# Latent projection stage: new order of the products within a block, and the first block's latents loaded in two halves

A Trainium2 kernel in raw Bass, reviewed for correctness before it was run.

## The reference

~~~python
import jax, jax.numpy as jnp
from jax import lax
import numpy as np
D_MODEL = 1024
BATCH = 1
SEQ = 1024
DEPTH = 1
DEC_BATCH = 1
DEC_SEQ = 2048
PAST_LEN = 128
D_MIX = D_MODEL
D_ATT = D_MIX // 2
D_POOL = D_MIX - D_ATT
N_HEADS = 8
QK_NOPE = 64
QK_ROPE = 32
V_DIM = D_ATT // N_HEADS
Q_LORA = 384
KV_LORA = 256
ROPE_THETA = 10000.0
Q_BLOCK = 128
POOL_WINDOWS = (2, 4, 8, 16)
N_POOL_GROUPS = len(POOL_WINDOWS)
POOL_GROUP = D_POOL // N_POOL_GROUPS
N_EXPERTS = 16
CAPACITY_FACTOR = 2
EXPERT_FF = 1024
D_IN = Q_LORA + KV_LORA + QK_ROPE + D_POOL
N_MOD = 6
EPS = 1e-6
kernel_name = "hymba_mla_pool_ec_moe_adaln_encoder"
def rmsnorm(x, gain=None):
    x32 = x.astype(jnp.float32)
    y = (x32 * lax.rsqrt(jnp.mean(x32 * x32, axis=-1, keepdims=True) + EPS)).astype(x.dtype)
    return y if gain is None else y * gain
def rope_tables(s, dtype):
    inv = ROPE_THETA ** (-jnp.arange(0, QK_ROPE, 2, dtype=jnp.float32) / QK_ROPE)
    ang = jnp.arange(s, dtype=jnp.float32)[:, None] * inv[None, :]
    return jnp.cos(ang)[:, None, :].astype(dtype), jnp.sin(ang)[:, None, :].astype(dtype)
def apply_rope(x, cos, sin):
    x1, x2 = jnp.split(x, 2, axis=-1)
    return jnp.concatenate([x1 * cos - x2 * sin, x2 * cos + x1 * sin], axis=-1)
def latent_attention(c_q, c_kv, k_pe, q_norm_g, kv_norm_g, w_uq, w_ukv):
    b, s, _ = c_q.shape
    q = (rmsnorm(c_q, q_norm_g) @ w_uq).reshape(b, s, N_HEADS, QK_NOPE + QK_ROPE)
    kv = (rmsnorm(c_kv, kv_norm_g) @ w_ukv).reshape(b, s, N_HEADS, QK_NOPE + V_DIM)
    cos, sin = rope_tables(s, c_q.dtype)
    q = jnp.concatenate([q[..., :QK_NOPE], apply_rope(q[..., QK_NOPE:], cos, sin)], axis=-1)
    k_pe = apply_rope(k_pe[:, :, None, :], cos, sin)
    k = jnp.concatenate([kv[..., :QK_NOPE],
                         jnp.broadcast_to(k_pe, (b, s, N_HEADS, QK_ROPE))], axis=-1)
    v = kv[..., QK_NOPE:]
    scale = (QK_NOPE + QK_ROPE) ** -0.5
    n_blk = s // Q_BLOCK
    q_blocks = (q * scale).reshape(b, n_blk, Q_BLOCK, N_HEADS, QK_NOPE + QK_ROPE).transpose(1, 0, 2, 3, 4)
    def attend(qb):
        scores = jnp.einsum('bqhd,bkhd->bhqk', qb, k, preferred_element_type=jnp.float32)
        p = jax.nn.softmax(scores, axis=-1).astype(v.dtype)
        return jnp.einsum('bhqk,bkhd->bqhd', p, v)
    o = lax.map(attend, q_blocks)
    return o.transpose(1, 0, 2, 3, 4).reshape(b, s, N_HEADS * V_DIM)
def multiscale_pool(u, w_pool, pool_scale):
    b, s, _ = u.shape
    ug = u.reshape(b, s, N_POOL_GROUPS, POOL_GROUP)
    cs = jnp.pad(jnp.cumsum(ug.astype(jnp.float32), axis=1), ((0, 0), (1, 0), (0, 0), (0, 0)))
    t = jnp.arange(s)
    means = []
    for g, w in enumerate(POOL_WINDOWS):
        lo = jnp.clip(t - w // 2, 0, s)
        hi = jnp.clip(t + (w - w // 2), 0, s)
        cs_g = cs[:, :, g, :]
        count = (hi - lo).astype(jnp.float32)[None, :, None]
        means.append((cs_g[:, hi] - cs_g[:, lo]) / count)
    mean = jnp.stack(means, axis=2)
    d = (mean - ug.astype(jnp.float32)).astype(u.dtype)
    y = jnp.einsum('bsgc,gcd->bsgd', d, w_pool).reshape(b, s, D_POOL)
    return y * pool_scale
def expert_choice_ffn(h, w_router, w_gate, w_up, w_down):
    b, s, d = h.shape
    n = b * s
    cap = CAPACITY_FACTOR * n // N_EXPERTS
    xf = h.reshape(n, d)
    logits = jnp.einsum('nd,de->ne', xf, w_router, preferred_element_type=jnp.float32)
    aff = jax.nn.softmax(logits, axis=-1)
    gates, idx = lax.top_k(aff.T, cap)
    xe = xf[idx]
    a = jnp.einsum('ecd,edf->ecf', xe, w_gate)
    u = jnp.einsum('ecd,edf->ecf', xe, w_up)
    ye = jnp.einsum('ecf,efd->ecd', jax.nn.silu(a) * u, w_down) * gates[..., None].astype(h.dtype)
    out = jnp.zeros_like(xf).at[idx.reshape(-1)].add(ye.reshape(-1, d))
    return out.reshape(b, s, d)
def encoder_layer(x, c, w_ada, b_ada, w_in, q_norm_g, kv_norm_g, w_uq, w_ukv,
                  w_pool, pool_scale, w_out, w_router, w_gate, w_up, w_down):
    mod = jax.nn.silu(c) @ w_ada + b_ada
    sh1, sc1, g1, sh2, sc2, g2 = jnp.split(mod[:, None, :], N_MOD, axis=-1)
    h = rmsnorm(x) * (1 + sc1) + sh1
    z = h @ w_in
    c_q, c_kv, k_pe, u = jnp.split(z, [Q_LORA, Q_LORA + KV_LORA, Q_LORA + KV_LORA + QK_ROPE], axis=-1)
    att = latent_attention(c_q, c_kv, k_pe, q_norm_g, kv_norm_g, w_uq, w_ukv)
    pool = multiscale_pool(u, w_pool, pool_scale)
    x = x + g1 * (jnp.concatenate([att, pool], axis=-1) @ w_out)
    h = rmsnorm(x) * (1 + sc2) + sh2
    return x + g2 * expert_choice_ffn(h, w_router, w_gate, w_up, w_down)
def setup_inputs(seed: int = 0) -> dict:
    key = jax.random.key(seed)
    ks = jax.random.split(key, 20)
    f32 = jnp.float32
    L = DEPTH
    def nrm(k, shape, scale):
        return jax.random.normal(k, shape, f32) * scale
    mod_offset = jnp.array([0.0, 0.0, 1.0, 0.0, 0.0, 1.0], f32)[None, :, None]
    b_ada = (nrm(ks[5], (L, N_MOD, D_MODEL), 0.02) + mod_offset).reshape(L, N_MOD * D_MODEL)
    return {
        "x_prompt": nrm(ks[0], (BATCH, SEQ, D_MODEL), 1.0),
        "x_sample": nrm(ks[1], (DEC_BATCH, DEC_SEQ, D_MODEL), 1.0),
        "c_prompt": nrm(ks[2], (BATCH, D_MODEL), 1.0),
        "c_sample": nrm(ks[3], (DEC_BATCH, D_MODEL), 1.0),
        "w_ada": nrm(ks[4], (L, D_MODEL, N_MOD * D_MODEL), 0.1 * D_MODEL ** -0.5),
        "b_ada": b_ada,
        "w_in": nrm(ks[6], (L, D_MODEL, D_IN), D_MODEL ** -0.5),
        "q_norm_g": 1.0 + nrm(ks[7], (L, Q_LORA), 0.02),
        "kv_norm_g": 1.0 + nrm(ks[8], (L, KV_LORA), 0.02),
        "w_uq": nrm(ks[9], (L, Q_LORA, N_HEADS * (QK_NOPE + QK_ROPE)), Q_LORA ** -0.5),
        "w_ukv": nrm(ks[10], (L, KV_LORA, N_HEADS * (QK_NOPE + V_DIM)), KV_LORA ** -0.5),
        "w_pool": nrm(ks[11], (L, N_POOL_GROUPS, POOL_GROUP, POOL_GROUP), POOL_GROUP ** -0.5),
        "pool_scale": 1.0 + nrm(ks[12], (L, D_POOL), 0.1),
        "w_out": nrm(ks[13], (L, D_MIX, D_MODEL), D_MIX ** -0.5),
        "w_router": nrm(ks[14], (L, D_MODEL, N_EXPERTS), D_MODEL ** -0.5),
        "w_gate": nrm(ks[15], (L, N_EXPERTS, D_MODEL, EXPERT_FF), D_MODEL ** -0.5),
        "w_up": nrm(ks[16], (L, N_EXPERTS, D_MODEL, EXPERT_FF), D_MODEL ** -0.5),
        "w_down": nrm(ks[17], (L, N_EXPERTS, EXPERT_FF, D_MODEL), EXPERT_FF ** -0.5),
        "final_norm_g": 1.0 + nrm(ks[18], (D_MODEL,), 0.02),
    }
def reference(x_prompt, x_sample, c_prompt, c_sample, w_ada, b_ada, w_in, q_norm_g, kv_norm_g,
              w_uq, w_ukv, w_pool, pool_scale, w_out, w_router, w_gate, w_up, w_down, final_norm_g):
    def trunk(x, c):
        for l in range(DEPTH):
            x = encoder_layer(x, c, w_ada[l], b_ada[l], w_in[l], q_norm_g[l], kv_norm_g[l],
                              w_uq[l], w_ukv[l], w_pool[l], pool_scale[l], w_out[l],
                              w_router[l], w_gate[l], w_up[l], w_down[l])
        return rmsnorm(x, final_norm_g)
    y_prompt = trunk(x_prompt, c_prompt)
    y_sample = trunk(x_sample, c_sample)
    return (y_prompt, y_sample)
_drawn_inputs = setup_inputs
def setup_inputs(seed=0):
    import zlib
    import numpy as np
    out = dict(_drawn_inputs(seed))
    spreads = {}
    factors = {'q_norm_g': 8.0, 'kv_norm_g': 8.0, 'final_norm_g': 8.386, 'pool_scale': 5.114}
    for name, (base, spread) in spreads.items():
        noise = np.random.default_rng([zlib.crc32(name.encode()), seed]).standard_normal(out[name].shape)
        drawn = base * np.exp(spread * noise) if base else spread * noise
        out[name] = __import__('jax').numpy.asarray(drawn.astype(out[name].dtype))
    for name, factor in factors.items():
        out[name] = (out[name] * factor).astype(out[name].dtype)
    return out
~~~

## The kernel before

This version passed the check below.

Parts that the change does not touch are left out, as marked.

~~~python
from contextlib import ExitStack
import numpy as np
import concourse.bass as bass
from concourse import mybir
F32 = mybir.dt.float32
F32R = mybir.dt.float32r
BF16 = mybir.dt.bfloat16
I32 = mybir.dt.int32
ALU = mybir.AluOpType
ACT = mybir.ActivationFunctionType
AX = mybir.AxisListType.X
P = 128
BANK = 512
D = 1024
KD = D // P
SEQS = (1024, 2048)
STARTS = (0, 1024)
TOKENS = sum(SEQS)
TILES = TOKENS // P
TILE0 = (0, SEQS[0] // P)
QL, KVL, ROPE, DP = 384, 256, 32, 512
D_IN = QL + KVL + ROPE + DP
HEADS, NOPE, VD = 8, 64, 64
QK = NOPE + ROPE
KQ, KKV = QL // P, KVL // P
KC = KQ + KKV
E = 16
FF = 1024
KF = FF // P
CAPS = tuple(2 * s // E for s in SEQS)
CT = tuple(c // P for c in CAPS)
EPS = 1e-6
WINDOWS = (2, 4, 8, 16)
QUADS, QUAD = 4, 32
# ... lines 35 to 41 left out
class Pools:
# ... lines 43 to 46 left out
    def sb(self, name, shape, dt=F32):
        return self.ctx.enter_context(self.nc.sbuf_tensor(f"{self.stage}_{name}", shape, dt))
    def ps(self, name, shape=(P, BANK), dt=F32):
        return self.ctx.enter_context(self.nc.psum_tensor(f"{self.stage}_{name}", list(shape), dt))
    def sem(self, name):
        s = self.ctx.enter_context(self.nc.semaphore(f"{self.stage}_{name}"))
# ... lines 53 to 62 left out
def in_proj(nc, w, keep):
    TB = 2
    UG = DP // P // TB
    NB = TILES // TB
    T = TB * P
    RING = 5
    HALF = BANK // 2
    EARLY = [(part, c) for c in range(D // BANK) for part in range(2)]
    LATE = [(part, c) for part in range(2, 6) for c in range(D // HALF)]
    PAIRS = KD // 2
    LOADS = [("a", i) for i in range(2 * PAIRS)]
# ... lines 74 to 77 left out
    SPOT = {load: i for i, load in enumerate(LOADS)}
    with ExitStack() as ctx:
# ... lines 80 to 101 left out
        ut = m.sb("ut", [P, 2, UG, T])
        ct = m.sb("ct", [P, 2, 2, KC * P], F32R)
        krt = m.sb("krt", [ROPE, 2, 2, P], F32R)
        eps = m.sb("eps", [P, 1])
# ... lines 106 to 157 left out
        def _(sp):
            def load(b):
                g = group(b)
                row = b * T - STARTS[g]
# ... lines 162 to 185 left out
            for g, name in enumerate(("c_prompt", "c_sample")):
                sp.dma_start(cond[:, g, :], w[name][0].rearrange("(p k) -> p k", k=KD)).then_inc(cond_in, 16)
            load(0)
            sp.dma_start(keep["ident"][:, :], w["k_ident"]).then_inc(tabs_in, 16)
            sp.dma_start(bias[:, :], w["b_ada"][0].rearrange("(j p) -> j p", p=P)).then_inc(tabs_in, 16)
            sp.dma_start(quads[:, :], w["k_quads"]).then_inc(tabs_in, 16)
            for kind, i in LOADS[:len(EARLY) * PAIRS + KD]:
                load_raw(kind, i)
            load(1)
            sp.dma_start(rope[:], w["k_rope"].rearrange("t p a c -> p t a c")).then_inc(rope_loaded, 16)
            for n in range(TILES):
                b = n // TB
                if n % TB == 0 and b + 2 < NB:
                    sp.wait_ge(xt_ready, KD // 2 * (b + 1))
                    load(b + 2)
                if late_of(n + 1) is not None:
                    for i in range(2):
# ... lines 203 to 206 left out
                sp.wait_ge(ct_lo_done, n + 1)
                sp.dma_start(w["s_ct"][n].rearrange("p (l c) -> p l c", l=2),
                             ct[:, n % 2].bitcast(F32)).then_inc(ct_stored[n % 2], 16)
                sp.dma_start(w["s_kr"][:, :, n * P:(n + 1) * P].rearrange("l r t -> r l t"),
                             krt[:, n % 2].bitcast(F32)).then_inc(ct_stored[n % 2], 16)
# ... lines 212 to 224 left out
        def _(act):
# ... lines 226 to 274 left out
            def latent_high(n):
                act.wait_ge(ct_ready, n + 1)
                if n >= 2:
                    act.wait_ge(ct_stored[n % 2], 32 * (n // 2))
                nc.scalar.activation(ct[:, n % 2, 0, 0:BANK], c_ps[0][:, :], ACT.Copy).then_inc(ct_hi_done, 1)
                nc.scalar.activation(ct[:, n % 2, 0, BANK:], c_ps[1][:, 0:P], ACT.Copy).then_inc(ct_hi_done, 1)
                nc.scalar.activation(krt[:, n % 2, 0, :], c_ps[1][0:ROPE, P:2 * P], ACT.Copy).then_inc(ct_hi_done, 1)
            act.wait_ge(cond_in, 32)
# ... lines 283 to 310 left out
        def _(dve):
# ... lines 312 to 369 left out
            for b in range(NB):
                for j in range(TB):
# ... lines 372 to 383 left out
                    H = ROPE // 2
# ... lines 385 to 410 left out
                    dve.wait_ge(ct_hi_done, 3 * (n + 1))
                    hi, lo = (ct[:, n % 2, i, :] for i in range(2))
                    if d is not None:
                        part, c = LATE[d]
# ... lines 415 to 421 left out
        def _(pe):
# ... lines 423 to 463 left out
            pe.wait_ge(tabs_in, 48)
            nc.tensor.transpose(q_ps[:, 0:6 * KD], bias[:, :], keep["ident"][0:6 * KD, 0:6 * KD]).then_inc(bias_turned, 1)
            pe.wait_ge(silu_done, 1)
            pe.wait_ge(partials_cleared, 3)
            for half in range(2):
                for i in (2 * half, 2 * half + 1):
                    early(i)
                for i in (2 * half, 2 * half + 1):
                    if half:
                        pe.wait_ge(mod_done, i - 1)
                    join(i, c_ps[i % 2], BANK // P)
                for c in (2 * half, 2 * half + 1):
                    turn(0, c)
            for b in range(NB):
                for j in range(TB):
                    n = TB * b + j
                    if n:
                        pe.wait_ge(z_normed, 2 * n)
                        pe.wait_ge(roped, 2 * n)
                        pe.wait_ge(z_squared, 2 * n)
                    token = slice(j * P, (j + 1) * P)
                    if b + 1 < NB and n:
                        turn(b + 1, 2 * j)
                    parts = ((q_ps, 0, QL), (kv_ps, QL, KVL + ROPE))
                    for part, k in (((p, k) for k in range(KD) for p in parts) if n == 0 else
                                    ((p, k) for p in parts for k in range(KD))):
                        ps, c0, size = part
                        if j == 0 and c0 == 0 and k % 2 == 0:
                            pe.wait_ge(h_lo_done, KD // 2 * b + k // 2 + 1)
                        if n == 0 and c0 == 0:
                            pe.wait_ge(w_lo_done, k + 1)
                        mm = product(ps[:, 0:size], hh[:, b % 2, k, token], hl[:, b % 2, k, token],
                                     wh[:, k, c0:c0 + size], wl[:, k, c0:c0 + size], k)
                    mm.then_inc(z_ready, 1)
                    if b + 1 < NB and n:
                        turn(b + 1, 2 * j + 1)
                    d = late_of(n)
                    if d is not None:
                        pe.wait_ge(ct_lo_done, n)
                        late(d)
                    if n >= 2:
                        pe.wait_ge(u_copied, n - 1)
                    for i in range(UG):
                        c0 = QL + KVL + ROPE + (j * UG + i) * P
                        for k in range(KD):
                            mm = product(u_ps[n % 2][:, i * T:(i + 1) * T], wh[:, k, c0:c0 + P], wl[:, k, c0:c0 + P],
                                         hh[:, b % 2, k, :], hl[:, b % 2, k, :], k)
                    mm.then_inc(u_ready, 1)
                    if n == 0:
                        for c in range(2):
                            turn(1, c)
                    pe.wait_ge(z_normed, 2 * (n + 1))
                    if n:
                        pe.wait_ge(ct_lo_done, n)
                    if d is not None:
                        join(len(EARLY) + d, c_ps[1][:, HALF:], HALF // P)
                    for c in range(KC):
                        mm = nc.tensor.transpose(c_ps[c // 4][:, c % 4 * P:(c % 4 + 1) * P],
                                                 zr[:, n % 2, c * P:(c + 1) * P], keep["ident"][:, :])
                    pe.wait_ge(roped, 2 * (n + 1))
                    mm = nc.tensor.transpose(c_ps[1][0:ROPE, P:2 * P], kr[:, n, :], keep["ident"][:, :])
                    mm.then_inc(ct_ready, 1)
HEAD_LOADS = 8
def head_tiles(keep, g, left):
    S = SEQS[g]
    NT = S // P
    size = 4 * S + (NT * 2 * VD if g else 0)
    heads = []
    for i in range(2 if g else 1):
        x = keep[f"ahead{g}"][:, i * size:(i + 1) * size]
        heads.append((x[:, 0:2 * S].rearrange("p (l t) -> p l t", l=2), x[:, 2 * S:4 * S].rearrange("p (l t) -> p l t", l=2),
                      x[:, 4 * S:].rearrange("p (t c) -> p t c", t=NT) if g else left and left[2][:, 0]))
    if left:
        q, k, v = left
        heads += [(q[:, i], k[:, i], v[:, i + 1]) for i in range(3)]
    return heads
def load_part(sp, w, g, n, heads, i, part, sem):
    S = SEQS[g]
    NT = S // P
    tokens = slice(STARTS[g], STARTS[g] + S)
    q, k, v = heads[i]
    if part < 4:
        dst, src = ((q[0:NOPE], w["s_qn"][:, n + i, :, tokens]), (q[NOPE:QK], w["s_qr"][:, n + i, :, tokens]),
                    (k[0:NOPE], w["s_kn"][:, n + i, :, tokens]), (k[NOPE:QK], w["s_kr"][:, :, tokens]))[part]
        src = src.rearrange("l r t -> r l t")
    elif part < 7:
        dst, row = ((k[QK:QK + 1, 0], 1), (k[QK:QK + 1, 1], 0), (q[QK:QK + 1, 1], 0))[part - 4]
        src = w["s_rows"][row:row + 1, 0:S]
    else:
        dst = v
        src = w["s_v"][TILE0[g]:TILE0[g] + NT, :, (n + i) * 2 * VD:(n + i + 1) * 2 * VD].rearrange("t p c -> p t c")
    sp.dma_start(dst.bitcast(F32), src).then_inc(sem, 16)
def latent_proj(nc, w, keep):
    TB = BANK // P
    NB = TILES // TB
    QT, KT, VT = 8, HEADS // 2, TB
    NQ = HEADS // 2
    RT = HEADS * ROPE // P
    BANKS = 8
    SLOTS = NQ + RT + KT + VT
    H = ROPE // 2
    PAD = max(WINDOWS) // 2
    SPAN = BANK
    JOBS = [(g, c, o) for g in (1, 0) for c in range(len(WINDOWS)) for o in range(0, SEQS[g], SPAN)]
    ORDER = []
    for i in range(4):
        ORDER += [("k", i), ("q", i), ("v", i)]
        if i % 2:
            ORDER += [("r", i // 2), ("t", i // 2)]
    PER = len(ORDER)
    JOBS_PER = len(JOBS) // NB
    POINTS = [PER * (i + 1) // JOBS_PER - 2 for i in range(JOBS_PER)]
    SIMPLE = [i for i, (kind, _) in enumerate(ORDER) if kind in "kqv"]
    SLOT = {"q": 0, "r": NQ, "k": NQ + RT, "v": NQ + RT + KT}
    with ExitStack() as ctx:
        m = Pools(nc, ctx, "prj")
        qraw = m.sb("qraw", [P, KQ, HEADS * QK])
        kvraw = m.sb("kvraw", [P, KKV, HEADS * (NOPE + VD)])
        gain = m.sb("gain", [P, KC])
        wq = m.sb("wq", [P, 2, KQ, QT * P], F32R)
        wk = m.sb("wk", [P, 2, KKV, KT * P], F32R)
        wv = m.sb("wv", [P, 2, KKV, HEADS * VD], F32R)
        cos = m.sb("cos", [P, max(SEQS)])
        sin = m.sb("sin", [P, max(SEQS)])
        ct = m.sb("ct", [P, 2, TB, 2, KC * P], F32R)
        out = m.sb("out", [P, SLOTS, 2, BANK], F32R)
        rows = m.sb("rows", [P, 2, max(SEQS) // P], F32R)
        prod = m.sb("prod", [P, 2, BANK])
        qf = m.sb("qf", [P, BANK])
        u = m.sb("u", [P, 2, SPAN + 2 * PAD])
        sums = m.sb("sums", [P, 2, SPAN + 2 * PAD])
        diff = m.sb("diff", [P, 2, SPAN])
        edge = m.sb("edge", [P, len(WINDOWS), 2 * PAD])
        ends = m.sb("ends", [P, 2 * PAD])
        ps = [m.ps(f"ps{i}") for i in range(BANKS)]
        gain_in = m.sem("gain_in")
        kv_in = m.sem("kv_in")
        q_in = m.sem("q_in")
        tabs_in = m.sem("tabs_in")
        ct_in = [m.sem(f"ct_in{i}") for i in range(2)]
        w_hi_done = m.sem("w_hi_done")
        w_lo_done = m.sem("w_lo_done")
        ready = m.sem("ready")
        hi_done = m.sem("hi_done")
        lo_done = m.sem("lo_done")
        prod_done = m.sem("prod_done")
        qf_done = m.sem("qf_done")
        rope_hi_done = m.sem("rope_hi_done")
        rope_lo_done = m.sem("rope_lo_done")
        stored = [m.sem(f"stored{i}") for i in range(SLOTS)]
        edge_in = m.sem("edge_in")
        ahead_in = m.sem("ahead_in")
        rows_set = m.sem("rows_set")
        rows_stored = m.sem("rows_stored")
        total_ready = m.sem("total_ready")
        ends_ready = m.sem("ends_ready")
        pads_set = m.sem("pads_set")
        u_in = [m.sem(f"u_in{i}") for i in range(2)]
        summed = m.sem("summed")
        diff_ready = m.sem("diff_ready")
        diff_stored = [m.sem(f"diff_stored{i}") for i in range(2)]
        block = ctx.enter_context(nc.Block())
        def ends_of(n):
            g, _, o = JOBS[n]
            return o == 0, o + SPAN == SEQS[g]
        def cut(raw, k, heads, c0, c1):
            return raw[:, k, :].rearrange("p (h c) -> p h c", h=heads)[:, :, c0:c1]
        def wide(x, heads):
            return x.rearrange("p (h c) -> p h c", h=heads)
        def pieces():
            V0 = HEADS * NOPE
            for k in range(KKV):
                g = gain[:, KQ + k:KQ + k + 1]
                yield cut(kvraw, k, HEADS, 0, NOPE), g, [wide(wk[:, i, k, :], HEADS) for i in range(2)]
                yield cut(kvraw, k, HEADS, NOPE, NOPE + VD), g, [wide(wv[:, i, k, :], HEADS) for i in range(2)]
            for k in range(KQ):
                g = gain[:, k:k + 1]
                yield cut(qraw, k, HEADS, 0, NOPE), g, [wide(wq[:, i, k, 0:V0], HEADS) for i in range(2)]
                r, t = ([wide(wq[:, i, k, V0 + j * HEADS * ROPE:V0 + (j + 1) * HEADS * ROPE], HEADS) for i in range(2)]
                        for j in range(2))
                yield cut(qraw, k, HEADS, NOPE, QK), g, r
                yield cut(qraw, k, HEADS, QK - H, QK), g, [x[:, :, 0:H] for x in t]
                yield cut(qraw, k, HEADS, NOPE, QK - H), g, [x[:, :, H:] for x in t]
        KV_PIECES = 2 * KKV
        ALL_PIECES = KV_PIECES + 4 * KQ
        def destination(kind, i, b):
            tokens = slice(b * BANK, (b + 1) * BANK)
            if kind == "v":
                return w["s_v"][b * TB + i]
            if kind == "r":
                return w["s_qr"][:, 4 * i:4 * i + 4, :, tokens].rearrange("l h r t -> (h r) l t")
            name = "s_qn" if kind == "q" else "s_kn"
            return w[name][:, 2 * i:2 * i + 2, :, tokens].rearrange("l h r t -> (h r) l t")
        def simple_before(i):
            return sum(1 for j in SIMPLE if j < i)
        @block.gpsimd
        def _(pool):
            m.clear_last(pool)
            step = sequence(summed)
            pads = sequence(pads_set)
            def set_pads(n):
                first, last = ends_of(n)
                if first:
                    pads(nc.gpsimd.memset(u[:, n % 2, 0:PAD], 0.0))
                if last:
                    pads(nc.gpsimd.memset(u[:, n % 2, PAD + SPAN:], 0.0))
            for i in range(2):
                nc.gpsimd.memset(rows[:, i, :].bitcast(F32), float(i)).then_inc(rows_set, 1)
            for n in range(2):
                set_pads(n)
            pool.wait_ge(edge_in, 16)
            for n, (g, c, o) in enumerate(JOBS):
                x = u[:, n % 2]
                pool.wait_ge(u_in[n % 2], 16 * (n // 2 + 1))
                if n >= 2:
                    pool.wait_ge(diff_stored[n % 2], 16 * (n // 2))
                first, last = ends_of(n)
                for lev in range(c + 1):
                    r = 1 << lev >> 1
                    lo, hi = 2 * r + (lev == 0), SPAN + 2 * PAD - 2 * r + (lev > 0)
                    src = sums[:, (lev - 1) % 2] if lev else x
                    before, behind = (src[:, lo - r:hi - r], src[:, lo + r:hi + r]) if lev else (src[:, lo - 1:hi - 1], src[:, lo:hi])
                    if lev == c:
                        cut = slice(PAD - lo, PAD - lo + SPAN)
                        nc.gpsimd.tensor_tensor(diff[:, n % 2], before[:, cut], behind[:, cut], ALU.add).then_inc(total_ready, 1)
                    else:
                        done = step(nc.gpsimd.tensor_tensor(sums[:, lev % 2, lo:hi], before, behind, ALU.add))
                        pool.wait_ge(summed, done)
                if first or last:
                    pool.wait_ge(total_ready, n + 1)
                for here, at, e0 in ((first, 0, 0), (last, SPAN - PAD, PAD)):
                    if here:
                        done = step(nc.gpsimd.tensor_tensor(ends[:, e0:e0 + PAD], diff[:, n % 2, at:at + PAD],
                                                            edge[:, c, e0:e0 + PAD], ALU.mult))
                        pool.wait_ge(summed, done)
                        done = step(nc.gpsimd.tensor_tensor(diff[:, n % 2, at:at + PAD], ends[:, e0:e0 + PAD],
                                                            x[:, PAD + at:2 * PAD + at], ALU.subtract))
                        pool.wait_ge(summed, done)
                pool.sem_inc(ends_ready, 1)
                if n + 2 < len(JOBS):
                    pool.wait_ge(diff_ready, n + 1)
                    set_pads(n + 2)
        @block.sync
        def _(sp):
            sp.dma_start(kvraw[:], w["w_ukv"][0].rearrange("(k p) n -> p k n", p=P)).then_inc(kv_in, 16)
            for name, k0, ks in (("q_norm_g", 0, KQ), ("kv_norm_g", KQ, KKV)):
                sp.dma_start(gain[:, k0:k0 + ks], w[name][0].rearrange("(k p) -> p k", p=P),
                             allow_slow_non_contiguous=True).then_inc(gain_in, 16)
            def load(b):
                sp.dma_start(ct[:, b % 2].bitcast(F32).rearrange("p t l c -> p t (l c)"),
                             w["s_ct"][b * TB:(b + 1) * TB].rearrange("t p c -> p t c")).then_inc(ct_in[b % 2], 16)
            def fetch(n):
                g, c, o = JOBS[n]
                a, b = max(o - PAD, 0), min(o + SPAN + PAD, SEQS[g])
                if n >= 2:
                    sp.wait_ge(diff_ready, n - 1)
                    sp.wait_ge(ends_ready, n - 1)
                sp.wait_ge(pads_set, sum(sum(ends_of(i)) for i in range(n + 1)))
                sp.dma_start(u[:, n % 2, PAD + a - o:PAD + b - o], w["s_ut"][c, :, STARTS[g] + a:STARTS[g] + b]
                             ).then_inc(u_in[n % 2], 16)
            def store_diff(n):
                g, c, o = JOBS[n]
                sp.wait_ge(diff_ready, n + 1)
                sp.wait_ge(ends_ready, n + 1)
                sp.dma_start(w["s_diff"][c, :, STARTS[g] + o:STARTS[g] + o + SPAN], diff[:, n % 2]
                             ).then_inc(diff_stored[n % 2], 16)
            load(0)
            for n in range(2):
                fetch(n)
            sp.dma_start(qraw[:], w["w_uq"][0].rearrange("(k p) n -> p k n", p=P)).then_inc(q_in, 16)
            for i in range(P // ROPE):
                sp.dma_start(cos[i * ROPE:(i + 1) * ROPE, :], w["k_rope_t"][0:ROPE, :]).then_inc(tabs_in, 16)
                sp.dma_start(sin[i * ROPE:(i + 1) * ROPE, :], w["k_rope_t"][ROPE:, :]).then_inc(tabs_in, 16)
            sp.dma_start(edge[:].rearrange("p a b -> p (a b)"), w["k_edge"].partition_broadcast(P)).then_inc(edge_in, 16)
            load(1)
            sp.wait_ge(rows_set, 2)
            sp.dma_start(w["s_rows"].rearrange("l (p c) -> p l c", p=P), rows[:].bitcast(F32)).then_inc(rows_stored, 16)
            for b in range(NB):
                simple = rope = 0
                for at, (kind, i) in enumerate(ORDER):
                    if at in POINTS:
                        n = JOBS_PER * b + POINTS.index(at)
                        store_diff(n)
                        if n + 2 < len(JOBS):
                            fetch(n + 2)
                    slot = SLOT.get(kind, 0) + i
                    if kind == "t":
                        continue
                    if kind == "r":
                        rope += 1
                        sp.wait_ge(rope_lo_done, b * RT + rope)
                    else:
                        simple += 1
                        sp.wait_ge(lo_done, b * len(SIMPLE) + simple)
                    if kind == "v":
                        src = out[:, slot].bitcast(F32).rearrange("p l n -> p (l n)")
                    else:
                        src = out[:, slot].bitcast(F32)
                    sp.dma_start(destination(kind, i, b), src).then_inc(stored[slot], 16)
                if b + 2 < NB:
                    sp.wait_ge(ready, (b + 1) * PER)
                    load(b + 2)
                if b == 0:
                    sp.wait_ge(rows_stored, 16)
                if b == SEQS[0] // BANK:
                    sp.wait_ge(w_lo_done, ALL_PIECES)
                    for slot in range(SLOTS):
                        sp.wait_ge(stored[slot], 16 * b)
                    for part in range(HEAD_LOADS - 1):
                        load_part(sp, w, 0, 0, head_tiles(keep, 0, None), 0, part, ahead_in)
            for slot in range(SLOTS):
                sp.wait_ge(stored[slot], 16 * NB)
            sp.wait_ge(ahead_in, 16 * (HEAD_LOADS - 1))
            for i in range(2):
                sp.wait_ge(diff_stored[i], 16 * len(JOBS) // 2)
        @block.tensor
        def _(pe):
            for b in range(NB):
                pe.wait_ge(ct_in[b % 2], 16 * (b // 2 + 1))
                for n, (kind, i) in enumerate(ORDER):
                    q = b * PER + n
                    if b == 0:
                        pe.wait_ge(w_lo_done, ALL_PIECES if kind in "qrt" else KV_PIECES)
                    if q >= BANKS:
                        old, (was, _) = (q - BANKS) // PER, ORDER[(q - BANKS) % PER]
                        at = (q - BANKS) % PER
                        if was in "rt":
                            pe.wait_ge(prod_done, 2 * old * RT + sum(1 for x, _ in ORDER[:at + 1] if x in "rt"))
                        else:
                            pe.wait_ge(lo_done, old * len(SIMPLE) + simple_before(at + 1))
                    dst = ps[q % BANKS][:, :]
                    ks = KQ if kind in "qrt" else KKV
                    for k in range(ks):
                        if kind == "v":
                            c = slice((KQ + k) * P, (KQ + k + 1) * P)
                            a_hi, a_lo = (ct[:, b % 2, i, l, c] for l in range(2))
                            b_hi, b_lo = (wv[:, l, k, :] for l in range(2))
                        else:
                            if kind == "k":
                                a_hi, a_lo = (wk[:, l, k, i * P:(i + 1) * P] for l in range(2))
                                c = slice((KQ + k) * P, (KQ + k + 1) * P)
                            else:
                                col = i + {"q": 0, "r": NQ, "t": NQ + RT}[kind]
                                a_hi, a_lo = (wq[:, l, k, col * P:(col + 1) * P] for l in range(2))
                                c = slice(k * P, (k + 1) * P)
                            b_hi, b_lo = (ct[:, b % 2, :, l, c] for l in range(2))
                        nc.tensor.matmul(dst, a_hi, b_hi, start=(k == 0), stop=False)
                        nc.tensor.matmul(dst, a_hi, b_lo, start=False, stop=False)
                        mm = nc.tensor.matmul(dst, a_lo, b_hi, start=False, stop=(k == ks - 1))
                    mm.then_inc(ready, 1)
        @block.scalar
        def _(act):
            act.wait_ge(gain_in, 32)
            for n, (src, g, dst) in enumerate(pieces()):
                act.wait_ge(kv_in if n < KV_PIECES else q_in, 16)
                nc.scalar.activation(dst[0], src, ACT.Copy, scale=g).then_inc(w_hi_done, 1)
            for b in range(NB):
                rope = 0
                for n, (kind, i) in enumerate(ORDER):
                    q = b * PER + n
                    slot = SLOT.get(kind, 0) + i
                    if kind == "r":
                        continue
                    if b and kind != "t":
                        act.wait_ge(stored[slot], 16 * b)
                    if kind == "t":
                        rope += 1
                        slot = SLOT["r"] + i
                        if b:
                            act.wait_ge(stored[slot], 16 * b)
                        act.wait_ge(qf_done, b * RT + rope)
                        nc.scalar.activation(out[:, slot, 0, :], qf[:, :], ACT.Copy).then_inc(rope_hi_done, 1)
                        continue
                    act.wait_ge(ready, q + 1)
                    if kind == "v":
                        hi = out[:, slot].rearrange("p l n -> p (l n)").rearrange("p (h x) -> p h x", h=HEADS)[:, :, 0:VD]
                        src = ps[q % BANKS][:, :].rearrange("p (h x) -> p h x", h=HEADS)
                    else:
                        hi, src = out[:, slot, 0, :], ps[q % BANKS][:, :]
                    nc.scalar.activation(hi, src, ACT.Copy).then_inc(hi_done, 1)
        @block.vector
        def _(dve):
            for n, (src, g, dst) in enumerate(pieces()):
                dve.wait_ge(w_hi_done, n + 1)
                nc.vector.scalar_tensor_tensor(dst[1], src, g, dst[0].bitcast(F32), ALU.mult,
                                               ALU.subtract).then_inc(w_lo_done, 1)
            def difference(n):
                c = JOBS[n][1]
                first, last = ends_of(n)
                a, b = PAD * first, SPAN - PAD * last
                dve.wait_ge(total_ready, n + 1)
                nc.vector.scalar_tensor_tensor(diff[:, n % 2, a:b], diff[:, n % 2, a:b], 1.0 / WINDOWS[c],
                                               u[:, n % 2, PAD + a:PAD + b], ALU.mult, ALU.subtract).then_inc(diff_ready, 1)
            dve.wait_ge(tabs_in, 2 * 16 * (P // ROPE))
            for b in range(NB):
                g = int(b * BANK >= STARTS[1])
                t0 = b * BANK - STARTS[g]
                simple = rope = 0
                for n, (kind, i) in enumerate(ORDER):
                    if n in POINTS:
                        difference(JOBS_PER * b + POINTS.index(n))
                    q = b * PER + n
                    slot = SLOT.get(kind, 0) + i
                    src = ps[q % BANKS][:, :]
                    if kind in "rt":
                        dve.wait_ge(ready, q + 1)
                        if kind == "r":
                            rope += 1
                            if b * RT + rope > 1:
                                dve.wait_ge(qf_done, b * RT + rope - 1)
                        table = cos if kind == "r" else sin
                        nc.vector.tensor_tensor(prod[:, int(kind == "t"), :], src, table[:, t0:t0 + BANK],
                                                ALU.mult).then_inc(prod_done, 1)
                        if kind == "t":
                            if b * RT + rope > 1:
                                dve.wait_ge(rope_lo_done, b * RT + rope - 1)
                            dve.wait_ge(prod_done, 2 * (b * RT + rope))
                            nc.vector.tensor_tensor(qf[:, :], prod[:, 0, :], prod[:, 1, :], ALU.add).then_inc(qf_done, 1)
                            dve.wait_ge(rope_hi_done, b * RT + rope)
                            hi, lo = (out[:, SLOT["r"] + i, l, :] for l in range(2))
                            nc.vector.tensor_tensor(lo, qf[:, :], hi.bitcast(F32), ALU.subtract).then_inc(rope_lo_done, 1)
                        continue
                    simple += 1
                    dve.wait_ge(hi_done, b * len(SIMPLE) + simple)
                    if kind == "v":
                        both = out[:, slot].rearrange("p l n -> p (l n)").rearrange("p (h x) -> p h x", h=HEADS)
# ... lines 890 to 894 left out
def attention(nc, w, keep, g):
    S = SEQS[g]
    NT = S // P
    NQB = S // BANK
    CB = BANK // P
    HU = 2 if NT == 16 else 4
    ITERS = HEADS // HU
    NG = HU * NQB
    PER = NG * NT
    RING = 4
    MB = 3
    LAG = 3
    TOP, LOW, SUM, DEN, ROW, INV = (2, 3, 4, 6, 7, 10) if NT == 8 else (2, 3, 4, 8, 9, 13)
    UNITS = [[u for u in range(NT) if 1 + u * (NT - 3) // NT == kt] for kt in range(NT)]
    SCALE = float(QK) ** -0.5
    t0 = TILE0[g]
    tokens = slice(STARTS[g], STARTS[g] + S)
    with ExitStack() as ctx:
# ... lines 913 to 918 left out
        READY = HU if g else 1
# ... lines 920 to 994 left out
        KA = HEADS * VD // P
        HALVES = D // BANK
        PLAIN = KA * HALVES
        WPT, FOLD_AT = 4, (5, 6, 8, 9, 11, 12, 14, 15)
# ... lines 999 to 1360 left out
def out_proj(nc, w, keep):
    BLOCKS = TILES // 2
    SPLIT = TILE0[1] // 2
    KA = HEADS * VD // P
# ... lines 1365 to 1590 left out
LIST_V = 5
LISTS_FIRST = 2
# ... lines 1593 to 1598 left out
def list_products(nc, keep, ps, e):
    NP = TILE0[1]
# ... lines 1601 to 1624 left out
def selection(nc, w, keep):
    ROUNDS = 15
    WAYS = 4
    PIECES = 4
    PARTS = 3
    N = TILES * E
    NP = TILE0[1]
    SLOTS = sum(CT)
    V = LIST_V
    VALUES = 12
    VALUES_FROM = 2
    groups = ((0, NP), (NP, TILES))
    thirds = ((0, NP), (NP, 2 * NP), (2 * NP, TILES))
    with ExitStack() as ctx:
# ... lines 1639 to 1799 left out
        def _(pe):
# ... lines 1801 to 1806 left out
            COLS = (WAYS - 1) * E
# ... lines 1808 to 1827 left out
def experts(nc, w, keep):
    CHUNKS = 6
    GU = 4
    PIECES = 4
    SLOTS = sum(CT)
    C = SLOTS * P
    NP = CT[0] * P
    KP = KD // PIECES
    R = 4
    BLOCKS = TILES // 2
    EARLY_BLOCKS = TILE0[1] // 2
    TURNS = ((0, 1), (2,), (3,), (4,), (5, 6), (7,))
    with ExitStack() as ctx:
# ... lines 1841 to 1901 left out
        DOWNS = 2 * SLOTS
# ... lines 1903 to 1907 left out
        LATER = E - LISTS_FIRST
        LIST_SLOTS = [range(f * LATER // (KF - 1), (f + 1) * LATER // (KF - 1)) for f in range(KF - 1)]
# ... lines 1910 to 1914 left out
        def _(sp):
            def load(e, c):
                s = c % 2
                if c < GU:
# ... lines 1919 to 1928 left out
            def body(e, last):
                after = e + 1
                for c in range(CHUNKS - 1 if last else CHUNKS):
# ... lines 1932 to 1936 left out
                    else:
                        sp.wait_ge(turned, 1)
                        sp.wait_ge(first_lo, PIECES)
                    load(*((e, c + 1) if c + 1 < CHUNKS else (after, 0)))
            sp.wait_ge(turned, 1)
            for g in range(2):
# ... lines 1943 to 2231 left out
def build(nc, w):
    keep = {}
    def tile(ctx, name, shape, dt=F32, side=None):
        keep[name] = ctx.enter_context(nc.sbuf_tensor(f"keep_{name}", shape, dt, side=side))
# ... lines 2236 to 2272 left out
SCRATCH = {
    "s_gates": [1, 4 * D],
    "s_ct": [TILES, P, 2 * KC * P],
    "s_kr": [2, ROPE, TOKENS],
    "s_qn": [2, HEADS, NOPE, TOKENS],
# ... lines 2278 to 2320 left out
INPUTS = ["x_prompt", "x_sample", "c_prompt", "c_sample", "w_ada", "b_ada", "w_in", "q_norm_g", "kv_norm_g",
          "w_uq", "w_ukv", "w_pool", "pool_scale", "w_out", "w_router", "w_gate", "w_up", "w_down",
          "final_norm_g"]
def kernel(**inputs):
# ... lines 2325 to 2329 left out
    for name, a in (*given.items(), *constants().items()):
        arrays[name] = a
        w[name] = nc.dram_tensor(name, list(a.shape), mybir.dt.from_np(a.dtype), kind="ExternalInput").ap()
    for name, shape in SCRATCH.items():
        w[name] = nc.dram_tensor(name, shape, F32, kind="Internal").ap()
    for g, name in enumerate(("y_prompt", "y_sample")):
        w[name] = nc.dram_tensor(name, [1, SEQS[g], D], F32, kind="ExternalOutput").ap()
# ... lines 2337 to 2340 left out
~~~

## The change

The stage should start its matrix products sooner. `ORDER` now puts the eight `k` and `v` products first, which need only the key/value weights and the key/value columns of the latents; the rotary and `q` products follow. For block 0 the latents arrive in two sets of four DMAs, the key/value columns before `qraw` and the query columns after it. TensorE waits for the first set before `k` and `v`, and for both sets before `q`, `r` and `t`.

~~~diff
--- before.py
+++ after.py
@@ -564,13 +564,11 @@
     H = ROPE // 2
     PAD = max(WINDOWS) // 2
     SPAN = BANK
     JOBS = [(g, c, o) for g in (1, 0) for c in range(len(WINDOWS)) for o in range(0, SEQS[g], SPAN)]
-    ORDER = []
-    for i in range(4):
-        ORDER += [("k", i), ("q", i), ("v", i)]
-        if i % 2:
-            ORDER += [("r", i // 2), ("t", i // 2)]
+    ORDER = [(kind, i) for i in range(4) for kind in "kv"]
+    ORDER += [(kind, i) for i in range(2) for kind in "rt"]
+    ORDER += [("q", i) for i in range(4)]
     PER = len(ORDER)
     JOBS_PER = len(JOBS) // NB
     POINTS = [PER * (i + 1) // JOBS_PER - 2 for i in range(JOBS_PER)]
     SIMPLE = [i for i, (kind, _) in enumerate(ORDER) if kind in "kqv"]
@@ -704,8 +702,12 @@
                     pool.wait_ge(diff_ready, n + 1)
                     set_pads(n + 2)
         @block.sync
         def _(sp):
+            def load_part_of_first(k0, k1):
+                src = w["s_ct"][0:TB].rearrange("t p (l c) -> p t l c", l=2)[:, :, :, k0 * P:k1 * P]
+                for t in range(TB):
+                    sp.dma_start(ct[:, 0, t, :, k0 * P:k1 * P].bitcast(F32), src[:, t]).then_inc(ct_in[0], 16)
             sp.dma_start(kvraw[:], w["w_ukv"][0].rearrange("(k p) n -> p k n", p=P)).then_inc(kv_in, 16)
             for name, k0, ks in (("q_norm_g", 0, KQ), ("kv_norm_g", KQ, KKV)):
                 sp.dma_start(gain[:, k0:k0 + ks], w[name][0].rearrange("(k p) -> p k", p=P),
                              allow_slow_non_contiguous=True).then_inc(gain_in, 16)
@@ -726,12 +728,13 @@
                 sp.wait_ge(diff_ready, n + 1)
                 sp.wait_ge(ends_ready, n + 1)
                 sp.dma_start(w["s_diff"][c, :, STARTS[g] + o:STARTS[g] + o + SPAN], diff[:, n % 2]
                              ).then_inc(diff_stored[n % 2], 16)
-            load(0)
+            load_part_of_first(KQ, KC)
             for n in range(2):
                 fetch(n)
             sp.dma_start(qraw[:], w["w_uq"][0].rearrange("(k p) n -> p k n", p=P)).then_inc(q_in, 16)
+            load_part_of_first(0, KQ)
             for i in range(P // ROPE):
                 sp.dma_start(cos[i * ROPE:(i + 1) * ROPE, :], w["k_rope_t"][0:ROPE, :]).then_inc(tabs_in, 16)
                 sp.dma_start(sin[i * ROPE:(i + 1) * ROPE, :], w["k_rope_t"][ROPE:, :]).then_inc(tabs_in, 16)
             sp.dma_start(edge[:].rearrange("p a b -> p (a b)"), w["k_edge"].partition_broadcast(P)).then_inc(edge_in, 16)
@@ -778,11 +781,14 @@
                 sp.wait_ge(diff_stored[i], 16 * len(JOBS) // 2)
         @block.tensor
         def _(pe):
             for b in range(NB):
-                pe.wait_ge(ct_in[b % 2], 16 * (b // 2 + 1))
+                if b:
+                    pe.wait_ge(ct_in[b % 2], 16 * (b // 2 + (1 if b % 2 else 2 * TB)))
                 for n, (kind, i) in enumerate(ORDER):
                     q = b * PER + n
+                    if b == 0:
+                        pe.wait_ge(ct_in[0], 16 * TB * (2 if kind in "qrt" else 1))
                     if b == 0:
                         pe.wait_ge(w_lo_done, ALL_PIECES if kind in "qrt" else KV_PIECES)
                     if q >= BANKS:
                         old, (was, _) = (q - BANKS) // PER, ORDER[(q - BANKS) % PER]
~~~

## The check

The check is the build for the chip, then a run in the instruction-level simulator with its race detector on. The run must end, and the outputs must be finite and agree with the reference within bounds. The ways it can end:

A. it passes
B. a data race: two accesses to the same memory (SBUF, PSUM or DRAM) that nothing orders, a PSUM bank conflict among them
C. a semaphore race: a wait that different increments can meet, or an increment or clear that is not ordered with a wait and can change what the wait sees
D. deadlock or hang: instructions wait on each other for ever, whether the build finds the cycle, the simulator stops, or the run times out
E. NaN or inf turns up in an output or on the way
F. wrong values: finite, but they differ from the reference by more than the check allows
G. a read of memory that was never written or still holds another tile's data, or an access out of bounds
H. the build refuses the kernel: no space, an operand or instruction that the hardware rules do not allow, or a check of the builder such as low-precision accumulation
I. the chip stops the program with an error

## The review, before the run

**Order and counts.** The new `ORDER` is k0 v0 k1 v1 k2 v2 k3 v3 r0 t0 r1 t1 q0 q1 q2 q3. `PER` stays 16 and `POINTS` stays 2, 6, 10, 14. `SIMPLE`, `simple_before` and the `prod_done` sum are derived from `ORDER`, so they follow it.

**PSUM.** Block 0's first eight products fill `ps[0..7]`. At q=8 (r0), PE waits for `lo_done` 1, the release of k0. At q=12 (q0) it waits for 5, the release of k2. At q=16 (k0 of block 1) it waits for `prod_done` 1, the read of r0. Each of these is the last reader of its bank. Safe.

**Rotary path.** Each r is still directly followed by its t. `prod` and `qf` are guarded by `qf_done`, `rope_lo_done` and `rope_hi_done` as before. ScalarE skips r and acts at t, in the same order as VectorE. No cycle.

**Deadlock.** ScalarE and VectorE split all weights before touching PSUM, and PE's first eight products need only free banks. SP reaches `store_diff` at the same positions as VectorE's `difference`. No cycle found.

**Weights.** `KV_PIECES` is 4, and those pieces come first in `pieces()`. `wk` and `wv` are complete when `w_lo_done` reaches 4. Safe.

**Shapes.** `src[:, t]` is [128, 2, n], and so is `ct[:, 0, t, :, k0 * P:k1 * P]`. The halves are columns 384..640 (k, v) and 0..384 (q, r, t), matching the matmul slices. The bitcast keeps the element size.

**Later blocks.** `ct_in[0]` ends block 0 at 8 × 16 = 128. Block 2 waits for 16 × (1 + 8) = 144 and block 4 for 160. Odd blocks wait for 16, 32 and 48 on `ct_in[1]`. `load(2)` is issued after `ready` reaches `PER`, by which time PE has seen 128. Safe.

**Block 0's latents: least trust.** Both halves increment one semaphore, `.then_inc(ct_in[0], 16)`. SP issues four key/value DMAs, then two `fetch` loads, `qraw` and four query DMAs. The only waits between are the `pads_set` waits inside `fetch`. Nothing waits for the first four to land, so all eight can be in flight together.

PE then runs `pe.wait_ge(ct_in[0], 16 * TB * (2 if kind in "qrt" else 1))`, which is 64 for k0. Sixty-four is meant to say that the four key/value DMAs are done. Three of them plus one query DMA also make 64, as do partial increments from all eight.

The Trainium skill's page "DMA: Bandwidth & Descriptors" says that completion is not FIFO per issuing engine, and that DMAs sharing a semaphore can fill each other's count. Issuing the key/value half first is therefore no guarantee. PE could read `ct[:, 0, i, l, c]` for a tile that is still landing. `w_lo_done` does not help: it orders `kvraw` and `gain`, not `ct`.

The wait for 128 is sound because it needs all eight. The surrounding code avoids partial waits: `kv_in` and `q_in` are separate, `gain_in` and `tabs_in` are waited at their full totals, and `ct_in` and `u_in` have one semaphore per buffer slot. The old block 0 used one DMA and one wait for 16. A race detector should object at the 64 wait, since different increments can meet it. The underlying hazard is also an unordered write and read of `ct`, so a data-race report is the second possibility. A second semaphore for the query half would close both.

**Numerics.** Products, their operands and the accumulation order over k are unchanged.

Chances: A 10%, B 6%, C 79%, D 2%, E 0.5%, F 1%, G 0.5%, H 1%, I 0%.

Forecast: C

## The result

The version failed with a semaphore race.

~~~text
SemaphoreRace: PE (I-5658) waits for semaphore $149 prj_ct_in0 >= 64, which can be met by SP (I-5254) (incremented it to 16), SP (I-5255) (incremented it to 32), SP (I-5256) (incremented it to 48), SP (I-5257) (incremented it to 64) and also by SP (I-5263) (incremented it to 80), SP (I-5264) (incremented it to 96), SP (I-5265) (incremented it to 112), SP (I-5266) (incremented it to 128): on hardware the wait may pass after either.
~~~

## The repair

A later version passed the same check. Against the failing version:

~~~diff
--- before.py
+++ after.py
@@ -589,18 +589,19 @@
         prod = m.sb("prod", [P, 2, BANK])
         qf = m.sb("qf", [P, BANK])
         u = m.sb("u", [P, 2, SPAN + 2 * PAD])
         sums = m.sb("sums", [P, 2, SPAN + 2 * PAD])
         diff = m.sb("diff", [P, 2, SPAN])
         edge = m.sb("edge", [P, len(WINDOWS), 2 * PAD])
         ends = m.sb("ends", [P, 2 * PAD])
         ps = [m.ps(f"ps{i}") for i in range(BANKS)]
         gain_in = m.sem("gain_in")
+        first_in = m.sem("first_in")
         kv_in = m.sem("kv_in")
         q_in = m.sem("q_in")
         tabs_in = m.sem("tabs_in")
         ct_in = [m.sem(f"ct_in{i}") for i in range(2)]
         w_hi_done = m.sem("w_hi_done")
         w_lo_done = m.sem("w_lo_done")
         ready = m.sem("ready")
         hi_done = m.sem("hi_done")
         lo_done = m.sem("lo_done")
@@ -697,22 +698,22 @@
                         done = step(nc.gpsimd.tensor_tensor(diff[:, n % 2, at:at + PAD], ends[:, e0:e0 + PAD],
                                                             x[:, PAD + at:2 * PAD + at], ALU.subtract))
                         pool.wait_ge(summed, done)
                 pool.sem_inc(ends_ready, 1)
                 if n + 2 < len(JOBS):
                     pool.wait_ge(diff_ready, n + 1)
                     set_pads(n + 2)
         @block.sync
         def _(sp):
-            def load_part_of_first(k0, k1):
+            def load_part_of_first(k0, k1, sem):
                 src = w["s_ct"][0:TB].rearrange("t p (l c) -> p t l c", l=2)[:, :, :, k0 * P:k1 * P]
                 for t in range(TB):
-                    sp.dma_start(ct[:, 0, t, :, k0 * P:k1 * P].bitcast(F32), src[:, t]).then_inc(ct_in[0], 16)
+                    sp.dma_start(ct[:, 0, t, :, k0 * P:k1 * P].bitcast(F32), src[:, t]).then_inc(sem, 16)
             sp.dma_start(kvraw[:], w["w_ukv"][0].rearrange("(k p) n -> p k n", p=P)).then_inc(kv_in, 16)
             for name, k0, ks in (("q_norm_g", 0, KQ), ("kv_norm_g", KQ, KKV)):
                 sp.dma_start(gain[:, k0:k0 + ks], w[name][0].rearrange("(k p) -> p k", p=P),
                              allow_slow_non_contiguous=True).then_inc(gain_in, 16)
             def load(b):
                 sp.dma_start(ct[:, b % 2].bitcast(F32).rearrange("p t l c -> p t (l c)"),
                              w["s_ct"][b * TB:(b + 1) * TB].rearrange("t p c -> p t c")).then_inc(ct_in[b % 2], 16)
             def fetch(n):
                 g, c, o = JOBS[n]
@@ -723,23 +724,23 @@
                 sp.wait_ge(pads_set, sum(sum(ends_of(i)) for i in range(n + 1)))
                 sp.dma_start(u[:, n % 2, PAD + a - o:PAD + b - o], w["s_ut"][c, :, STARTS[g] + a:STARTS[g] + b]
                              ).then_inc(u_in[n % 2], 16)
             def store_diff(n):
                 g, c, o = JOBS[n]
                 sp.wait_ge(diff_ready, n + 1)
                 sp.wait_ge(ends_ready, n + 1)
                 sp.dma_start(w["s_diff"][c, :, STARTS[g] + o:STARTS[g] + o + SPAN], diff[:, n % 2]
                              ).then_inc(diff_stored[n % 2], 16)
-            load_part_of_first(KQ, KC)
+            load_part_of_first(KQ, KC, first_in)
             for n in range(2):
                 fetch(n)
             sp.dma_start(qraw[:], w["w_uq"][0].rearrange("(k p) n -> p k n", p=P)).then_inc(q_in, 16)
-            load_part_of_first(0, KQ)
+            load_part_of_first(0, KQ, ct_in[0])
             for i in range(P // ROPE):
                 sp.dma_start(cos[i * ROPE:(i + 1) * ROPE, :], w["k_rope_t"][0:ROPE, :]).then_inc(tabs_in, 16)
                 sp.dma_start(sin[i * ROPE:(i + 1) * ROPE, :], w["k_rope_t"][ROPE:, :]).then_inc(tabs_in, 16)
             sp.dma_start(edge[:].rearrange("p a b -> p (a b)"), w["k_edge"].partition_broadcast(P)).then_inc(edge_in, 16)
             load(1)
             sp.wait_ge(rows_set, 2)
             sp.dma_start(w["s_rows"].rearrange("l (p c) -> p l c", p=P), rows[:].bitcast(F32)).then_inc(rows_stored, 16)
             for b in range(NB):
                 simple = rope = 0
@@ -777,23 +778,23 @@
             for slot in range(SLOTS):
                 sp.wait_ge(stored[slot], 16 * NB)
             sp.wait_ge(ahead_in, 16 * (HEAD_LOADS - 1))
             for i in range(2):
                 sp.wait_ge(diff_stored[i], 16 * len(JOBS) // 2)
         @block.tensor
         def _(pe):
             for b in range(NB):
                 if b:
-                    pe.wait_ge(ct_in[b % 2], 16 * (b // 2 + (1 if b % 2 else 2 * TB)))
+                    pe.wait_ge(ct_in[b % 2], 16 * (b // 2 + (1 if b % 2 else TB)))
                 for n, (kind, i) in enumerate(ORDER):
                     q = b * PER + n
                     if b == 0:
-                        pe.wait_ge(ct_in[0], 16 * TB * (2 if kind in "qrt" else 1))
+                        pe.wait_ge(ct_in[0] if kind in "qrt" else first_in, 16 * TB)
                     if b == 0:
                         pe.wait_ge(w_lo_done, ALL_PIECES if kind in "qrt" else KV_PIECES)
                     if q >= BANKS:
                         old, (was, _) = (q - BANKS) // PER, ORDER[(q - BANKS) % PER]
                         at = (q - BANKS) % PER
                         if was in "rt":
                             pe.wait_ge(prod_done, 2 * old * RT + sum(1 for x, _ in ORDER[:at + 1] if x in "rt"))
                         else:
                             pe.wait_ge(lo_done, old * len(SIMPLE) + simple_before(at + 1))
~~~

## Which parts matter

Each of these was run through the same check:

- only the part of the repair at lines 598 to 598 (from `kv_in = m.sem("kv_in")`) of the failing version: failed with a semaphore race, as before
- only the part of the repair at lines 786 to 786 (from `pe.wait_ge(ct_in[b % 2], 16 * (b // 2 + (1 if b % 2 else 2 * TB)))`) of the failing version: failed with a semaphore race, as before
- the repair without its part at lines 786 to 786 (from `pe.wait_ge(ct_in[b % 2], 16 * (b // 2 + (1 if b % 2 else 2 * TB)))`) of the failing version: deadlocked ("DeadlockException: Deadlock detected! / simulate(): machine quiescent with 16 timeline(s) still parked — deadlock: /   core 0 I-5051: parked on SemWait { wait: SyncWait { sync_type: semaphore, id: 185, ant_name: Some("prj_diff_ready"), wait_mode: sem_ge_imm, wait_value: Some(9), wait_reg: None }, receive_overhead_ns: 8 }")
- the repair without its part at lines 790 to 790 (from `pe.wait_ge(ct_in[0], 16 * TB * (2 if kind in "qrt" else 1))`) of the failing version: deadlocked ("DeadlockException: Deadlock detected! / simulate(): machine quiescent with 17 timeline(s) still parked — deadlock: /   core 0 I-4985: parked on SemWait { wait: SyncWait { sync_type: semaphore, id: 185, ant_name: Some("prj_diff_ready"), wait_mode: sem_ge_imm, wait_value: Some(3), wait_reg: None }, receive_overhead_ns: 35 }")

## Why

**The fault.** Block 0's latents for `ct[:, 0]` arrive in eight DMAs. Four carry the key/value columns, from `load_part_of_first(KQ, KC)`, and four carry the query columns, from `load_part_of_first(0, KQ)`. All eight end in `.then_inc(ct_in[0], 16)`. SP issues both sets without waiting for the first to land; the only waits between them are the `pads_set` waits in `fetch`.

PE waits before each product of block 0 with `pe.wait_ge(ct_in[0], 16 * TB * (2 if kind in "qrt" else 1))`. `TB` is `BANK // P` = 4, so `k` and `v` products wait for 64 and `q`, `r` and `t` products wait for 128. The 128 is the total of all eight and can be met in only one way. The 64 is half of it. In the simulator's order the key/value DMAs give 16, 32, 48 and 64, and the query DMAs 80, 96, 112 and 128. Nothing enforces that order, so three key/value DMAs and one query DMA also make 64.

The message says this. I-5254 to I-5257 are four increments in a row up to 64, and I-5263 to I-5266 are the four up to 128. By code order these are the two sets. The five numbers between them fit two waits, two `u` loads and the `qraw` load.

**What cures it.** The key/value set now increments `first_in`, and the query set alone increments `ct_in[0]`. PE waits with `pe.wait_ge(ct_in[0] if kind in "qrt" else first_in, 16 * TB)`. Each wait asks for 64, the full sum of its own four DMAs. `load(2)`, the next increment of `ct_in[0]`, is issued only after `ready` reaches 16, which PE gives after its 64-wait at `r0`. So the repair orders the reads after the data; it does not merely quiet the checker.

**The recount.** `ct_in[0]` now stands at 64 after block 0, not 128, so block 2 must wait for 16 × (1 + 4) = 80 and block 4 for 96.

- Without the change at 786, block 2 waits for 144. `load(2)` brings the semaphore only to 80, and `load(4)` waits for block 2's products. PE parks before block 2, VectorE never reaches `difference(8)`, and `diff_ready` stays at 8. The parked wait for 9 fits GpSimd's trip n = 8.
- Without the change at 790, PE passes its 64-waits on the query loads, then waits for 128 at `r0`. The semaphore stays at 64, because `load(2)` needs 16 products. VectorE has done `difference(0)` and `difference(1)` and stops at `r0`, item 8, before the point at item 10. The parked wait for 3 fits GpSimd's trip n = 2.
- The declaration of `first_in` alone, or line 786 alone, leaves the shared semaphore, and the race stays.

The new `sem` argument and its two calls were not run separately. The new `ORDER`, the column split of the loads and `POINTS` are unchanged in the passing version and are not the fault.

**Not settled.** Whether the detector would also have reported a data race on `ct` is not shown, since the semaphore race came first. In the run without line 790 no wait names `first_in`, so the key/value reads are unordered by it; that run shows only the deadlock. The engine behind each printed parked wait is inferred from the code order and the counts.

## On a chip

It could do harm on a chip: PE could pass 64 while a key/value tile is still landing and multiply stale bytes of `ct`, giving wrong keys or values for block 0. This rests on the Trainium skill's "DMA: Bandwidth & Descriptors", which says that DMAs in flight on one semaphore can fill each other's count and reports stale reads seen on trn2. The wait on `w_lo_done` may often hide it, and this kernel was not run on a chip.

## The review in hindsight

The review was right. The step that decided it was to ask which sets of increments can make 64: "Three of them plus one query DMA also make 64, as do partial increments from all eight." It also separated this wait from the sound one for 128, and ruled out `w_lo_done` as a guard of `ct`.

One real gap is in the fix it offered: "A second semaphore for the query half would close both." That leaves out the recount. With either half moved to its own semaphore, `ct_in[0]` ends block 0 at 64, so the `2 * TB` in block 2's wait and the wait of 128 in block 0 must change too. The runs without line 786 and without line 790, made with the key/value half moved instead, both deadlocked. The review had worked out the 128 and 144 itself, so the numbers were at hand.

## What to carry to other kernels

When one load is split so that a consumer can start on the first part, give each part its own semaphore. A wait for less than the total of the DMAs that may be in flight on one semaphore does not say which of them finished, because issue order on one engine is not completion order. For each wait, check that its count is the full sum of every DMA that can have been issued on that semaphore by then, leaving out only DMAs that are issued after the counted ones have been waited for. After moving increments to another semaphore, recount every later wait on the old one: here a stale count left in either place turned the race into a deadlock.
